# A change to a kernel

A Trainium2 kernel in raw Bass. Each change is traced through the code before it is run; then its result is given, and at the end why.

## The inputs

From the reference program:

~~~python
D_MODEL = 1024
BATCH = 1
SEQ = 512
DEPTH = 1
CHUNK = 64
N_LEFT_CHUNKS = 8
BAND = (N_LEFT_CHUNKS + 1) * CHUNK
A_HEADS = 8
A_HEAD_DIM = 64
A_WIDTH = A_HEADS * A_HEAD_DIM
REL_CLIP = 256
B_HEADS = 8
B_HEAD_DIM = 64
B_WIDTH = B_HEADS * B_HEAD_DIM
IDX_HEADS = 8
IDX_DIM = 32
TOPK_MAX = 256
Q_BLOCK = 128
ROPE_THETA = 500000.0
ROT_DIM_B = B_HEAD_DIM // 4
ROT_DIM_IDX = IDX_DIM // 4
EPS = 1e-6
NEG = -1e30
SPLIT_SIZES = (
    A_WIDTH, A_WIDTH, A_WIDTH, A_WIDTH,
    B_WIDTH, B_HEAD_DIM, B_HEAD_DIM, B_WIDTH,
    IDX_HEADS * IDX_DIM, IDX_DIM, IDX_HEADS,
    D_MODEL, D_MODEL,
)
IN_WIDTH = sum(SPLIT_SIZES)
DEPTH_2 = 2
N_MIXERS = 2
N_LRU_LAYERS = (DEPTH_2 + 1) // 2
N_FOX_LAYERS = DEPTH_2 // 2
LRU_WIDTH = 1536
LRU_BLOCKS = 12
LRU_BLOCK_W = LRU_WIDTH // LRU_BLOCKS
CONV_WIDTH = 4
LRU_C = 8.0
FOX_HEADS = 16
FOX_HEAD_DIM = 64
FOX_WIDTH = FOX_HEADS * FOX_HEAD_DIM
NEG_INF = -1e30
_drawn_inputs = setup_inputs
def setup_inputs(seed=0):
    out = dict(first_inputs(seed))
    for name, value in second_inputs(seed + 1).items():
        if name != "x":
            out[name + "_2"] = value
    return out
def setup_inputs(seed=0):
    import zlib
    import numpy as np
    out = dict(_drawn_inputs(seed))
    spreads = {}
    factors = {'norm_gain': 4.272,
     'b_merge': 8.0,
     'rel_bias': 6.996,
     'lru_ba_2': 35.425,
     'lru_bx_2': 22.708}
    for name, (base, spread) in spreads.items():
        noise = np.random.default_rng([zlib.crc32(name.encode()), seed]).standard_normal(out[name].shape)
        drawn = base * np.exp(spread * noise) if base else spread * noise
        out[name] = __import__('jax').numpy.asarray(drawn.astype(out[name].dtype))
    for name, factor in factors.items():
        out[name] = (out[name] * factor).astype(out[name].dtype)
    return out
~~~

## The kernel

This version passes the check below. Parts that the changes do not touch are left out, as marked.

~~~python
from contextlib import ExitStack
import numpy as np
S, D, P = 512, 1024, 128
KD = D // P
TB = S // P
HD = 64
CH = 64
TOPK = min(256, S // 4)
LRU_T = 12
LRU_G = 3
A_PAIRS, B_PAIRS, F_PAIRS = 4, 4, 8
PAIR_B0 = A_PAIRS
PAIR_F0 = A_PAIRS + B_PAIRS
PAIRS = A_PAIRS + B_PAIRS + F_PAIRS
EPS = 1e-6
BIG = 1e30
NOT_ADMITTED, TAKEN = -1e38, -3e38
EXT = 5 * P
RAW, RING = 2, 4
# ... lines 20 to 30 stand in the diff
    out = {}
    for p in range(first_pair, last_pair):
# ... lines 33 to 43 left out
def make_plan():
    accs, units, widths = [], [], []
    def unit(name, width=KD * P):
        units.append(name)
        widths.append(width)
        return len(units) - 1
    def acc(name, blocks):
        accs.append((name, blocks))
    def whole(name):
        u = unit(name)
        acc(name, [(u, k) for k in range(KD)])
# ... lines 55 to 78 left out
    for t in range(KD):
# ... lines 80 to 82 left out
        acc(("pa", t), [(u, k) for k in range(4)])
        acc(("pb", t), [(u, 4 + k) for k in range(4)])
# ... lines 85 to 109 stand in the diff
        if half == 1:
            acc(("cum", 0), [])
# ... lines 112 to 117 left out
    second = slots_of_heads(PAIR_F0, PAIRS)
    for n in range(2 * PAIR_F0, 2 * PAIRS):
# ... lines 120 to 126 stand in the diff
            last_use[u] = (a, i)
    steps, acc_done, unit_free = 0, {}, {}
# ... lines 129 to 137 left out
        acc_done[name] = steps
    bank, used, turn = {}, [0] * 8, {"two": 0, "six": 0}
# ... lines 140 to 145 left out
        bank[name] = (b, used[b])
# ... lines 147 to 150 left out
PLAN = make_plan()
def build_program(nc, xT, vecs, rel_ext, b_f, consts, rope, wstream, outT):
# ... lines 153 to 158 left out
    units, widths, blocks_of = PLAN["units"], PLAN["widths"], PLAN["blocks"]
    acc_done, unit_free, bank_use = PLAN["acc_done"], PLAN["unit_free"], PLAN["bank"]
    NU = len(units)
    slot, before, ring_order = {}, {}, []
# ... lines 163 to 170 stand in the diff
                before[u] = ring_order[-RING]
# ... lines 172 to 175 left out
    OFF = [0, P, 3 * P, 6 * P]
    NP = 10 * P
    S_PARTS = [(3,), (0, 2), (1,)]
    S_BANK = [0, 1, 0]
    S_COL = {3: 0, 0: 0, 2: P, 1: 0}
    M_COL = {3: 0, 0: 1, 2: 2, 1: 3}
    T_PARTS = [(0,), (1, 3), (2,)]
    T_BANK = [0, 1, 0]
    T_OFF = {0: 0, 1: 4 * P, 3: 7 * P, 2: 8 * P}
    WK = [0, 0, 2 * P, 5 * P, 9 * P]
    ctx = ExitStack()
    with ctx:
        def sb(name, shape, dt):
            return ctx.enter_context(nc.sbuf_tensor(name, shape, dt))
        def sem(name):
            return ctx.enter_context(nc.semaphore(name))
        XH = sb("xn_hi", [P, KD, S], f32r)
        XL = sb("xn_lo", [P, KD, S], f32r)
        wraw = sb("w_raw", [P, RAW, KD * P], f32)
        whi = sb("w_hi", [P, RING, KD * P], f32r)
        wlo = sb("w_lo", [P, RING, KD * P], f32r)
        prob = sb("prob", [P, 2, NP], f32)
        PTH = sb("probT_hi", [P, NP], f32r)
# ... lines 199 to 209 stand in the diff
        rotb = sb("rot_b", [P, P], f32r)
        roti = sb("rot_i", [P, P], f32r)
# ... lines 212 to 222 left out
        def zone(first_kib, spec):
            with ExitStack() as z:
                if first_kib:
                    z.enter_context(nc.sbuf_tensor(f"below_{spec[0][0]}", [P, first_kib * 256], f32))
                return [z.enter_context(nc.sbuf_tensor(*x)) for x in spec]
        QH, QL, KH, KL, VBH, VBL, bias, wk, MB, ROPE = zone(0, [
            ("q_hi", [P, 2, S], f32r), ("q_lo", [P, 2, S], f32r),
            ("k_hi", [P, 2, S], f32r), ("k_lo", [P, 2, S], f32r),
            ("vb_hi", [P, TB, P], f32r), ("vb_lo", [P, TB, P], f32r),
            ("bias", [P, 2, S], f32), ("index_score", [P, WK[4]], f32),
            ("top_mask", [P, NP], bf16), ("rope", [P, 4, S], f32)])
        VH, VL = zone(39, [("va_hi", [P, TB, S], f32r), ("va_lo", [P, TB, S], f32r)])
        YAH, YAL = zone(55, [("ya_hi", [P, 4, S], f32r), ("ya_lo", [P, 4, S], f32r)])
        GA, = zone(72, [("gate_a", [P, KD, S], f32)])
        XT, = zone(55, [("x_in", [P, KD, S], f32)])
        YBH, YBL = zone(39, [("yb_hi", [P, 4, S], f32r), ("yb_lo", [P, 4, S], f32r)])
        MGH, MGL = zone(0, [("merged_hi", [P, KD, S], f32r), ("merged_lo", [P, KD, S], f32r)])
        RES, = zone(72, [("res", [P, KD, S], f32)])
        YLH, YLL = zone(0, [("yl_hi", [P, LRU_T, S], f32r), ("yl_lo", [P, LRU_T, S], f32r)])
# ... lines 242 to 248 stand in the diff
            ("cum_q", [P, 4, S], bf16), ("cum_k", [P, 4, S], bf16),
            ("upto", [P, S], f32)])
        RES2, = zone(16, [("res_back", [P, KD, S], f32)])
        GB = tmp[:, 2:4, :]
        pj = [ctx.enter_context(nc.psum_tensor(f"acc{i}", [P, S], f32)) for i in range(2)]
        sbank = [ctx.enter_context(nc.psum_tensor(f"scores{i}", [P, S], f32)) for i in range(2)]
        tbank = [ctx.enter_context(nc.psum_tensor(f"probT{i}", [P, S], f32)) for i in range(2)]
        obank = [ctx.enter_context(nc.psum_tensor(f"out{i}", [P, S], f32)) for i in range(2)]
# ... lines 257 to 260 left out
        vec_loaded = sem("vec_loaded")
# ... lines 262 to 271 left out
        acc_act = sem("acc_act_read")
# ... lines 273 to 278 left out
        sq_ready = sem("square_ready")
        root_ready = sem("root_ready")
# ... lines 281 to 283 left out
        mult_ready = sem("mult_ready")
# ... lines 285 to 287 left out
        consts_ready = sem("consts_ready")
        w_lo = sem("w_lo_ready")
        xn_f32 = sem("xn_f32_ready")
        xn_lo = sem("xn_lo_ready")
# ... lines 292 to 298 left out
        o_taken = sem("out_taken")
# ... lines 300 to 306 stand in the diff
        xc_lo = sem("conv_lo_ready")
        mult_sq = sem("mult_squared_ready")
# ... lines 309 to 311 left out
        yl_f32 = sem("recurrence_y_ready")
# ... lines 313 to 315 left out
        gemm_steps = sem("gemm_steps")
        index_done = sem("index_scores_done")
# ... lines 318 to 323 stand in the diff
        def bank_of(name):
            return (pj + sbank + tbank + obank)[bank_use[name][0]]
        def freed(name):
            b, use = bank_use[name]
            return acc_free[b], use + 1
        rope_order = [name for name, _ in PLAN["accs"] if name[0].endswith("_rot")]
        rope_number = {(name[0][:-4], name[1]): i for i, name in enumerate(rope_order)}
        def cparts(negative, j):
# ... lines 332 to 338 stand in the diff
                sp.dma_start(XT[:, 2 * i:2 * i + 2, :], xT[:, 2 * i:2 * i + 2, :]).then_inc(x_loaded[i], 16)
# ... lines 340 to 387 left out
        def _(pe):
# ... lines 389 to 393 left out
            def open_bank(name):
                b, use = bank_use[name]
                if use >= 1:
# ... lines 397 to 403 stand in the diff
                if PLAN["last_use"][u] == (PLAN["order"][name], i) or i == len(blocks_of[name]) - 1:
                    last.then_inc(gemm_steps, 1)
            def gemm(name, rhs_hi, rhs_lo, first=0, end=None, ready=None):
                blocks = blocks_of[name]
                end = len(blocks) if end is None else end
                if first == 0:
                    open_bank(name)
                for i in range(first, end):
                    u, b = blocks[i]
                    if i == 0 or blocks[i - 1][0] != u:
                        pe.wait_ge(w_lo, u + 1)
                    if ready is not None:
                        pe.wait_ge(ready[0], ready[1] + i + 1)
                    wh, wl = weights(u, b)
                    last = three(bank_of(name)[:, :], wh, wl, rhs_hi[:, i, :], rhs_lo[:, i, :],
                                 i == 0, i == len(blocks) - 1)
                    close(name, i, last)
# ... lines 421 to 438 left out
            def small_values(name, n, xbase=None):
# ... lines 440 to 452 left out
                last.then_inc(gemm_steps, 1)
            def rotate(name):
                src = (name[0][:-4], name[1])
                rot = roti if src[0] in ("ik", "iq") else rotb
                open_bank(name)
# ... lines 458 to 467 stand in the diff
                if part == 0 and n % 2 == 0:
# ... lines 469 to 534 left out
            def attention(n0, n1, fills, tail):
                for n in range(n0, n1 + 1):
# ... lines 537 to 547 left out
                    for name in names:
                        if name[0].endswith("_rot"):
                            rotate(name)
                        else:
                            gemm(name, XH, XL)
# ... lines 553 to 559 stand in the diff
            for name in (("ik", 0), ("iq", 0), ("iq", 1)):
                gemm(name, XH, XL)
                rotate((name[0] + "_rot", name[1]))
            pe.wait_ge(rope_lo, 3)
            pe.wait_ge(v_lo, TB)
# ... lines 565 to 578 left out
            for t in range(KD):
                if t >= 2:
                    gemm(("zb", t), XH, XL)
                for name, yh, yl, base in ((("pa", t), YAH, YAL, 0), (("pb", t), YBH, YBL, 4)):
                    if t == 0:
                        pe.wait_ge(y_lo, base + 4)
# ... lines 585 to 592 stand in the diff
                    open_bank(name)
                    (u, b), = blocks_of[name]
                    pe.wait_ge(w_lo, u + 1)
                    wh, wl = weights(u, b)
# ... lines 597 to 616 stand in the diff
            pe.wait_ge(ls_ready, 2)
            pe.wait_ge(upto_loaded, 16)
            for kb in range(TB):
                last = mm(bank_of(("cum", 0))[0:16, kb * P:S], sp[:, 5, kb * 16:kb * 16 + 16],
                          upto[:, 0:S - kb * P], start=kb == 0, stop=kb == TB - 1)
            last.then_inc(gemm_steps, 1)
            values(("vf", 1))
            gemm(("q", PAIR_F0), XH, XL)
            gemm(("k", PAIR_F0), XH, XL)
# ... lines 626 to 632 stand in the diff
        def rope_parts(name):
# ... lines 634 to 637 left out
                return KH[:, 1, :], KL[:, 1, :]
# ... lines 639 to 644 stand in the diff
            return VFH, VFL, slice(name[1] * S, name[1] * S + S)
# ... lines 646 to 653 left out
        class Refill:
# ... lines 655 to 663 left out
            def after(self, name):
                while self.next < NU and unit_free.get(before.get(self.next), 0) <= acc_done[name]:
                    self.split(self.next)
                    self.next += 1
# ... lines 668 to 679 stand in the diff
                kind, i = name
                refill.need(name)
                act.wait_ge(gemm_steps, acc_done[name])
                if kind not in ("va", "vf"):
                    ps = bank_of(name)
# ... lines 685 to 694 left out
                elif kind in ("q", "k"):
                    A((QH if kind == "q" else KH)[:, i % 2, :], ps[:, :], ACT.Copy,
                      scale=HD ** -0.5 if kind == "q" else 1.0).then_inc(acc_act, 1)
                elif kind in ("g", "gl"):
                    if kind == "g" and i >= 2:
                        act.wait_ge(o_taken, 2 * i - 2)
                    if kind == "gl" and i >= 2:
# ... lines 702 to 715 stand in the diff
                        act.wait_ge(xc_ready, i - 1)
                        act.wait_ge(mult_sq, i - 1)
                        act.wait_ge(xc_hi, i - 1)
                    A(prob[:, i % 2, 3:3 + S], ps[:, :], ACT.Copy)
                    A(prob[:, i % 2, 640:640 + S], ps[:, :], ACT.Identity, scale=vcol(vec, "conv_w", 4 * i + 3),
                      bias=vcol(vec, "conv_b", i)).then_inc(freed(name)[0], 1)
# ... lines 722 to 737 stand in the diff
                A(rope_parts(name)[0], tmp[:, 2, :], ACT.Copy,
                  scale=HD ** -0.5 if name[0] == "q" else 1.0).then_inc(rope_hi, 1)
# ... lines 740 to 780 left out
            def square(src, t, scale=1.0, into=None):
                if t == 0:
                    A(sq[:, into or 0, :], src, ACT.Square, scale=scale).then_inc(sq_ready, 1)
                else:
                    k = squares[0]
                    A(yt[:, k % 2, :], src, ACT.Square, scale=scale).then_inc(sq_ready, 1)
                    squares[0] += 1
            def normalised(r):
# ... lines 789 to 794 stand in the diff
                if t >= 3:
                    act.wait_ge(sq_used, t - 2)
# ... lines 797 to 803 stand in the diff
            for name in (("ik", 0), ("iq", 0), ("iq", 1)):
# ... lines 805 to 829 left out
            def residual_squares(kind, used, finals=False):
                for t in range(KD):
# ... lines 832 to 834 left out
                    if finals:
# ... lines 836 to 840 left out
                        else:
                            A(yt[:, 0, :], src, ACT.Square).then_inc(sq_ready, 1)
                            A(yt[:, 1, :], src, ACT.Square, scale=vcol(vec, "final1", t)).then_inc(sq_ready, 1)
                    else:
                        if t >= 3:
                            act.wait_ge(sq_used, used + t - 2)
                        square(src, t)
# ... lines 848 to 857 stand in the diff
            def decays(c):
                j = c % LRU_G
                evacuate(("r", c))
                evacuate(("i", c))
                if c >= LRU_G:
                    act.wait_ge(yl_f32, c - LRU_G + 1)
                act.wait_ge(*freed(("r", c)))
                for dst, func, k in ((LA[:, j, :], ACT.Exp, 0), (squared_decay(c), ACT.Exp, 1),
                                     (LV[:, j, :], ACT.Tanh, 2)):
                    last = A(dst, tmp[:, 0, :], func, scale=rate[:, k, c:c + 1], bias=rate[:, k, c:c + 1])
                last.then_inc(decay_ready, 1)
# ... lines 869 to 896 stand in the diff
            A(sp[:, 1, :], sp[:, 1, :], ACT.Exp).then_inc(ls_exp, 1)
# ... lines 898 to 900 left out
            evacuate(("q", PAIR_F0))
# ... lines 902 to 909 stand in the diff
            TS = dve.tensor_scalar
            STT = dve.scalar_tensor_tensor
            own = [0]
            def step(ins):
                own[0] += 1
                ins.then_inc(dve_own, 1)
            def settle():
                dve.wait_ge(dve_own, own[0])
# ... lines 918 to 924 stand in the diff
            def low(dst, src, hi, scale=1.0):
# ... lines 926 to 928 left out
            def evacuate(name):
                kind, i = name
                refill.need(name)
                if name in act_read:
                    dve.wait_ge(acc_act, act_read[name])
                elif kind not in ("va", "vf"):
                    dve.wait_ge(gemm_steps, acc_done[name])
                if kind in ("va", "vf"):
                    vh, vl, cols = values_of(name)
                    first = 0 if kind == "va" else TB * (1 + i)
                    for t in range(TB):
                        dve.wait_ge(v_hi, first + t + 1)
                        low(vl[:, t, cols], tok[t][:, :], vh[:, t, cols]).then_inc(v_lo, 1)
                    refill.after(name)
                    return
                ps, free = bank_of(name), freed(name)[0]
                if kind == "vbiw":
                    both = ps[:, 0:72 * TB].rearrange("p (t n) -> p t n", n=72)
                    low(VBL[:, :, 0:HD], both[:, :, 0:HD], VBH[:, :, 0:HD])
                    low(VBL[:, :, HD:P], both[:, :, 0:HD], VBH[:, :, HD:P])
                    TS(iw[:, :, :], both[:, :, HD:72], 8 ** -0.5 * 32 ** -0.5, None, ALU.mult).then_inc(free, 1)
                elif name in rope_number:
                    cos = ROPE[:, 2 if kind in ("ik", "iq") else 0, :]
                    low(KL[:, 0, :], ps[:, :], KH[:, 0, :])
                    T(tmp[:, 0, :], ps[:, :], cos, ALU.mult).then_inc(free, 1)
                elif kind in ("q", "k"):
                    hi, lo = (QH, QL) if kind == "q" else (KH, KL)
                    low(lo[:, i % 2, :], ps[:, :], hi[:, i % 2, :],
                        HD ** -0.5 if kind == "q" else 1.0).then_inc(free, 1)
                elif kind in ("g", "gl"):
                    STT(sg[:, i % 2, :], sg[:, i % 2, :], 1.0, ps[:, :], ALU.add, ALU.mult).then_inc(free, 1)
                refill.after(name)
# ... lines 961 to 1052 left out
            def normalise(r, src, gain, root):
                def full(t):
                    if t >= 2:
                        dve.wait_ge(xn_lo, KD * r + t - 1)
                    STT(tmp[:, 2 + t % 2, :], src[:, t, :], gain(t), root, ALU.mult, ALU.mult)\
                        .then_inc(xn_f32, 1)
                def part(t):
                    dve.wait_ge(xn_hi, KD * r + t + 1)
                    low(XL[:, t, :], tmp[:, 2 + t % 2, :], XH[:, t, :]).then_inc(xn_lo, 1)
                full(0)
                for t in range(1, KD):
                    full(t)
                    part(t - 1)
                part(KD - 1)
            def log_sigmoid(src, n, dst, count):
# ... lines 1068 to 1087 left out
                STT(dst, p, -2.0, s, ALU.mult, ALU.add).then_inc(ls_ready, 1)
            dve.memset(ones[:, :], 1.0).then_inc(ones_ready, 1)
# ... lines 1090 to 1117 stand in the diff
            for name in (("ik", 0), ("iq", 0), ("iq", 1)):
# ... lines 1119 to 1166 left out
            for t in range(KD):
# ... lines 1168 to 1181 left out
                T(yt[:, t % 2, :], tmp[:, 0, :], tmp[:, 1, :], ALU.add).then_inc(mg_sum, 1)
# ... lines 1183 to 1185 left out
                refill.after(("pb", t))
# ... lines 1187 to 1195 stand in the diff
                        if t > 0:
                            one_square(t, used + t - 1, (buf + t - 1) % 2)
                for t in range(KD):
                    name = (kind, t)
                    refill.need(name)
# ... lines 1201 to 1231 stand in the diff
                xb, xc = prob[:, c % 2, :], prob[:, c % 2, 640:640 + S]
                refill.need(("xb", c))
                dve.wait_ge(*freed(("xb", c)))
                if c >= 2:
                    dve.wait_ge(mult_sq, c - 1)
                tap = lambda i: vcol(vec, "conv_w", 4 * c + i)
                for i in (2, 1):
                    step(STT(xc, xb[:, i:i + S], tap(i), xc, ALU.mult, ALU.add))
# ... lines 1240 to 1245 stand in the diff
                low(PTL[:, cs], xc, PTH[:, cs]).then_inc(xc_lo, 1)
            def decays(c):
                j = c % LRU_G
                refill.need(("i", c))
# ... lines 1250 to 1256 stand in the diff
                STT(lv, squared_decay(c), 1.0, lv, ALU.add, ALU.mult).then_inc(mult_sq, 1)
            def scan(c):
                j = c % LRU_G
                dve.wait_ge(mult_ready, c // LRU_G + 1)
                step(T(LX[:, j, :], LX[:, j, :], LV[:, j, :], ALU.mult))
                settle()
                step(dve.tensor_tensor_scan(LV[:, j, :], LA[:, j, :], LX[:, j, :], 0.0, ALU.mult, ALU.add))
                settle()
                dve.wait_ge(*freed(("gl", c)))
                STT(yt[:, c % 2, :], sg[:, c % 2, :], 0.5, LV[:, j, :], ALU.mult, ALU.mult).then_inc(yl_f32, 1)
            def yl_parts(c):
                tiles_y[0] += 1
# ... lines 1269 to 1298 stand in the diff
                last = T(sp[:, 0, t * 16:t * 16 + 16], bank_of(("f", 0))[:, t * 16:t * 16 + 16], bfb[:, :], ALU.add)
            last.then_inc(freed(("f", 0))[0], 1)
            dve.wait_ge(*freed(("f", 0)))
# ... lines 1302 to 1316 left out
            last.then_inc(cum_split, 1)
            evacuate(("vf", 1))
            evacuate(("q", PAIR_F0))
            evacuate(("k", PAIR_F0))
# ... lines 1321 to 1330 stand in the diff
    con[:, 0:P] = np.eye(P)
# ... lines 1332 to 1349 left out
def pack(w_in, w_a, w_b, w_out, lru_in, wa, wx, lru_out, fox_in, fox_out):
    stream = np.zeros((len(PLAN["units"]), P, KD * P), np.float32)
    def columns(w, c0, n, k0=0, k1=None):
        part = w[k0 * P:(w.shape[0] if k1 is None else k1 * P), c0:c0 + n]
        return part.reshape(-1, P, n).transpose(1, 0, 2).reshape(P, -1)
    lout = np.concatenate([columns(lru_out, t * P, P) for t in range(KD)], axis=1)
    for u, (kind, i) in enumerate(PLAN["units"]):
# ... lines 1357 to 1371 left out
        elif kind in ("q", "k", "g") and i < PAIR_B0:
            part = columns(w_in, {"q": 0, "k": 512, "g": 1536}[kind] + i * P, P)
        elif kind in ("q", "g") and i < PAIR_F0:
            part = columns(w_in, {"q": 2048, "g": 2688}[kind] + (i - PAIR_B0) * P, P)
        elif kind in ("q", "k", "g"):
            part = columns(fox_in, {"q": 0, "k": 1024, "g": 3072}[kind] + (i - PAIR_F0) * P, P)
        elif kind == "branch":
            part = np.concatenate([columns(w_a, i * P, P), columns(w_b, i * P, P)], axis=1)
# ... lines 1380 to 1387 stand in the diff
            part = columns(lru_in, LRU_T * P + i * P, P)
# ... lines 1389 to 1392 left out
        elif kind in ("vf0", "vf1"):
# ... lines 1394 to 1398 left out
def kernel(**inputs):
# ... lines 1400 to 1402 left out
    a = {k: np.asarray(v) for k, v in inputs.items()}
# ... lines 1404 to 1413 stand in the diff
        "xT": a["x"][0].T.reshape(KD, P, S).transpose(1, 0, 2),
# ... lines 1415 to 1432 left out
~~~

## The check

Each version is built for the chip and then run in the instruction-level simulator with its race detector on. The run must end, and the outputs must be finite and agree with the reference within bounds. A version can fail by a data race, a semaphore race, a deadlock, NaN or inf, wrong values, a read of memory that it has not written, or a refusal by the build. The simulator fills memory that was never written with NaN and refuses most reads of bytes that still belong to an earlier tile. The race detector takes semaphore waits and drains, with what follows from them, as order. Queue order serves between TensorE's matmuls and transposes, except in the row-tile case below; on another engine it does not order a compute instruction's write after an earlier compute instruction's read, whatever the distance. It also counts as data races, when nothing orders them, two engines on one PSUM bank and 32-partition quadrant, reads included; two matmuls from different row tiles of one tiling mode into one bank and quadrant; and two Pool instructions in which different Q7 cores both read or both write the same 16 partitions, the cores being counted from each operand's start partition. A wait on an engine's compute instruction covers its earlier compute instructions. Most reads of SBUF or PSUM bytes last written under another tensor's name are refused, padding included.

## Change 1, to the kernel above

~~~diff
--- before.py
+++ after.py
@@ -20,11 +20,12 @@
 VEC = {}
 _at = 0
 for _name, _n in (("gain1", KD), ("final1", KD), ("gain2", KD), ("gain3", KD), ("final2", KD),
-                  ("bma", KD), ("bmb", KD), ("conv_w", 4 * LRU_T), ("conv_b", LRU_T),
-                  ("ba", LRU_T), ("bx", LRU_T), ("ap", LRU_T)):
+                  ("conv_w", 4 * LRU_T), ("conv_b", LRU_T),
+                  ("bma", KD), ("bmb", KD), ("ba", LRU_T), ("bx", LRU_T), ("ap", LRU_T)):
     VEC[_name] = _at
     _at += _n
 NVEC = _at
+HALVED = slice(VEC["bma"], VEC["ap"])
 CON = {"ident": 0, "rot_b": 128, "rot_i": 256, "tri": 384, "half": 512, "upto": 640}
 NCON = 640 + S
 def slots_of_heads(first_pair, last_pair):
@@ -85,25 +86,20 @@
     for t in range(KD):
         whole(("wout", t))
     acc(("ssq", 1), [])
-    acc(("ssq", 2), [])
-    for g in range(LRU_T // LRU_G):
-        w = unit(("wax", g), 2 * LRU_G * P)
-        def ri(j):
-            acc(("r", LRU_G * g + j), [(w, 2 * j)])
-            acc(("i", LRU_G * g + j), [(w, 2 * j + 1)])
-        whole(("xb", LRU_G * g))
-        whole(("xb", LRU_G * g + 1))
-        ri(0)
-        whole(("xb", LRU_G * g + 2))
-        ri(1)
-        whole(("gl", LRU_G * g))
-        ri(2)
-        whole(("gl", LRU_G * g + 1))
-        whole(("gl", LRU_G * g + 2))
+    whole(("xb", 0))
+    for c in range(LRU_T):
+        if c + 1 < LRU_T:
+            whole(("xb", c + 1))
+        w = unit(("wax", c), 2 * P)
+        acc(("r", c), [(w, 0)])
+        acc(("i", c), [(w, 1)])
+        if c >= 1:
+            whole(("gl", c - 1))
+    whole(("gl", LRU_T - 1))
     lo = [unit(("lout", j)) for j in range(LRU_T)]
     for t in range(KD):
         acc(("lo", t), [(lo[(LRU_T * t + k) // KD], (LRU_T * t + k) % KD) for k in range(LRU_T)])
-    acc(("ssq", 3), [])
+    acc(("ssq", 2), [])
     u = unit(("f", 0), KD * 16)
     acc(("f", 0), [(u, k) for k in range(KD)])
     for half in range(2):
@@ -120,7 +116,7 @@
         fill(second[n])
     for t in range(KD):
         whole(("fo", t))
-    acc(("ssq", 4), [])
+    acc(("ssq", 3), [])
     last_use = {}
     for a, (_, blocks) in enumerate(accs):
         for i, (u, _) in enumerate(blocks):
@@ -163,8 +159,8 @@
     for u, name in enumerate(units):
         if name[0] == "wax":
             slot[u] = None
-            if name[1] > 0:
-                before[u] = units.index(("wax", name[1] - 1))
+            if name[1] >= LRU_G:
+                before[u] = units.index(("wax", name[1] - LRU_G))
         else:
             slot[u] = len(ring_order) % RING
             if len(ring_order) >= RING:
@@ -199,11 +195,14 @@
         PTL = sb("probT_lo", [P, NP], f32r)
         tmp = sb("tmp", [P, 4, S], f32)
         sq = prob[:, 1, 0:2 * S].rearrange("p (a b) -> p a b", a=2)
-        rstd = sb("rstd", [P, 2, S], f32)
+        diag = sb("diag", [P, S], f32)
+        decay2 = sb("decay_squared", [P, S], f32)
+        mean = sb("mean_square", [P, 2 * TB], f32)
+        root = sb("row_factor", [P, 4, 2 * TB], f32)
         sg = sb("gate", [P, 2, S], f32)
         yt = sb("y_f32", [P, 2, S], f32)
         vec = sb("vec", [P, NVEC], f32)
-        hvec = sb("half_vec", [P, NVEC], f32)
+        hvec = sb("half_vec", [P, HALVED.stop - HALVED.start], f32)
         g12 = sb("gain12", [P, KD], f32)
         ident = sb("ident", [P, P], f32)
         ones = sb("ones", [P, P], f32)
@@ -242,7 +241,7 @@
         LA, LX, LV, WAXH, WAXL = zone(48, [
             ("decay", [P, LRU_G, S], f32), ("gated_x", [P, LRU_G, S], f32),
             ("mult", [P, LRU_G, S], f32),
-            ("wax_hi", [P, 2 * LRU_G * P], f32r), ("wax_lo", [P, 2 * LRU_G * P], f32r)])
+            ("wax_hi", [P, LRU_G, 2 * P], f32r), ("wax_lo", [P, LRU_G, 2 * P], f32r)])
         VFH, VFL, YFH, YFL, CQ, CK, upto = zone(16, [
             ("vf_hi", [P, TB, 2 * S], f32r), ("vf_lo", [P, TB, 2 * S], f32r),
             ("yf_hi", [P, KD, S], f32r), ("yf_lo", [P, KD, S], f32r),
@@ -300,7 +299,7 @@
         y_lo = sem("y_lo_ready")
         sq_used = sem("square_used")
         var_ready = sem("var_ready")
-        rstd2_ready = sem("rstd2_ready")
+        diag_ready = sem("diag_ready")
         mg_sum = sem("merged_sum_ready")
         mg_lo = sem("merged_lo_ready")
         xc_ready = sem("conv_ready")
@@ -318,6 +317,7 @@
         s_done = sem("scores_done")
         t_done = sem("transpose_done")
         o_done = sem("out_done")
+        factor_ready = sem("factor_ready")
         bias_ready = sem("bias_ready")
         cum_ones = sem("cum_ones_ready")
         block = ctx.enter_context(nc.Block())
@@ -332,7 +332,7 @@
             at = (3 * negative + j) * S // 2
             return prob[0:16, :, :].rearrange("h a b -> h (a b)")[:, at:at + S // 2].bitcast(bf16)
         def squared_decay(c):
-            return tmp[:, 3, :] if c % 2 == 0 else rstd[:, 1, :]
+            return tmp[:, 3, :] if c % 2 == 0 else decay2[:, :]
         @block.sync
         def _(sp):
             for i in range(4):
@@ -397,7 +397,8 @@
                     pe.wait_ge(acc_free[b], use)
             def weights(u, b):
                 if slot[u] is None:
-                    return WAXH[:, b * P:b * P + P], WAXL[:, b * P:b * P + P]
+                    c = units[u][1] % LRU_G
+                    return WAXH[:, c, b * P:b * P + P], WAXL[:, c, b * P:b * P + P]
                 return whi[:, slot[u], b * P:b * P + P], wlo[:, slot[u], b * P:b * P + P]
             def close(name, i, last):
                 u = blocks_of[name][i][0]
@@ -458,10 +459,21 @@
                 pe.wait_ge(*freed(src))
                 mm(bank_of(name)[:, :], rot[:, :], KH[:, 0, :], start=True, stop=False)
                 mm(bank_of(name)[:, :], rot[:, :], KL[:, 0, :], start=False, stop=True).then_inc(gemm_steps, 1)
-            def sum_squares(name, src, count):
+            def sum_squares(name, count, sums=1):
                 open_bank(name)
                 pe.wait_ge(sq_used, count)
-                mm(bank_of(name)[:, :], ones[:, :], src, start=True, stop=True).then_inc(gemm_steps, 1)
+                for j in range(sums):
+                    for t in range(TB):
+                        o = TB * j + t
+                        last = mm(bank_of(name)[:, o:o + 1], sq[:, j, t * P:t * P + P], ones[:, 0:1],
+                                  start=True, stop=True)
+                last.then_inc(gemm_steps, 1)
+            def broadcast(n, dst):
+                pe.wait_ge(diag_ready, n)
+                for t in range(TB):
+                    ts = slice(t * P, t * P + P)
+                    last = mm(dst[:, ts], ones[:, :], diag[:, ts], start=True, stop=True)
+                last.then_inc(factor_ready, 1)
             def scores(n, part):
                 pair, r0 = n // 2, HD * (n % 2)
                 rows = slice(r0, r0 + HD)
@@ -553,7 +565,8 @@
                     if n > n0:
                         outputs(n - 1)
             pe.wait_ge(ones_ready, 1)
-            sum_squares(("ssq", 0), sq[:, 0, :], KD - 1)
+            sum_squares(("ssq", 0), KD - 1)
+            broadcast(1, obank[1])
             values(("va", 0))
             small_values(("vbiw", 0), 72)
             pe.wait_ge(consts_ready, 1)
@@ -585,8 +598,8 @@
                     gemm(name, yh, yl)
             for t in range(KD):
                 gemm(("wout", t), MGH, MGL, ready=(mg_lo, 0) if t == 0 else None)
-            sum_squares(("ssq", 1), sq[:, 0, :], 3 * (KD - 1))
-            sum_squares(("ssq", 2), sq[:, 1, :], 3 * (KD - 1))
+            sum_squares(("ssq", 1), 3 * (KD - 1), 2)
+            broadcast(2, obank[1])
             def gate_inputs(c):
                 pe.wait_ge(xc_lo, c + 1)
                 for name in (("r", c), ("i", c)):
@@ -597,20 +610,19 @@
                     cs = slice((c % 2) * S, (c % 2) * S + S)
                     last = three(bank_of(name)[:, :], wh, wl, PTH[:, cs], PTL[:, cs], True, True)
                     close(name, 0, last)
-            for g in range(LRU_T // LRU_G):
-                c = LRU_G * g
-                gemm(("xb", c), XH, XL, ready=(xn_lo, KD) if g == 0 else None)
-                gemm(("xb", c + 1), XH, XL)
+            gemm(("xb", 0), XH, XL, ready=(xn_lo, KD))
+            for c in range(LRU_T):
+                if c + 1 < LRU_T:
+                    gemm(("xb", c + 1), XH, XL)
                 gate_inputs(c)
-                gemm(("xb", c + 2), XH, XL)
-                gate_inputs(c + 1)
-                gemm(("gl", c), XH, XL)
-                gate_inputs(c + 2)
-                gemm(("gl", c + 1), XH, XL)
-                gemm(("gl", c + 2), XH, XL)
+                if c >= 1:
+                    gemm(("gl", c - 1), XH, XL)
+            gemm(("gl", LRU_T - 1), XH, XL)
+            broadcast(3, obank[0])
             for t in range(KD):
                 gemm(("lo", t), YLH, YLL, ready=(y_lo, 8) if t == 0 else None)
-            sum_squares(("ssq", 3), sq[:, 0, :], 4 * (KD - 1))
+            sum_squares(("ssq", 2), 4 * (KD - 1))
+            broadcast(4, obank[1])
             small_values(("f", 0), 16, 2 * KD)
             values(("vf", 0))
             open_bank(("cum", 0))
@@ -626,7 +638,8 @@
             attention(2 * PAIR_F0, 2 * PAIRS, slots_of_heads(PAIR_F0, PAIRS), [])
             for t in range(KD):
                 gemm(("fo", t), YFH, YFL, ready=(y_lo, 8 + LRU_T) if t == 0 else None)
-            sum_squares(("ssq", 4), sq[:, 0, :], 5 * (KD - 1))
+            sum_squares(("ssq", 3), 5 * (KD - 1))
+            broadcast(5, obank[1])
         act_kinds = ("vbiw", "ik", "iq", "kb", "q", "k", "g", "gl")
         act_order = [name for name, _ in PLAN["accs"] if name[0] in act_kinds]
         act_read = {name: i + 1 for i, name in enumerate(act_order)}
@@ -639,6 +652,9 @@
             return QH[:, i % 2, :], QL[:, i % 2, :]
         def vcol(tensor, name, i):
             return tensor[:, VEC[name] + i:VEC[name] + i + 1]
+        def halved(name, i):
+            c = VEC[name] - HALVED.start + i
+            return hvec[:, c:c + 1]
         def values_of(name):
             if name[0] == "va":
                 return VH, VL, slice(0, S)
@@ -668,12 +684,13 @@
         @block.scalar
         def _(act):
             act.dma_start(vec[:, :], vecs).then_inc(vec_loaded, 16)
+            act.dma_start(ident[:, :], consts[:, 0:P]).then_inc(vec_loaded, 16)
             A = act.activation
             def split(u):
                 act.wait_ge(w_loaded[u % RAW], 16 * (u // RAW + 1))
                 if u in before:
                     act.wait_ge(gemm_steps, unit_free[before[u]])
-                dst = WAXH[:, :] if slot[u] is None else whi[:, slot[u], 0:widths[u]]
+                dst = WAXH[:, units[u][1] % LRU_G, :] if slot[u] is None else whi[:, slot[u], 0:widths[u]]
                 A(dst, wraw[:, u % RAW, 0:widths[u]], ACT.Copy).then_inc(w_hi, 1)
             refill = Refill(split)
             def evacuate(name):
@@ -702,14 +719,14 @@
                         act.wait_ge(yl_f32, i - 1)
                     A(sg[:, i % 2, :], ps[:, :], ACT.Tanh, scale=0.5).then_inc(acc_act, 1)
                 elif kind == "za":
-                    A(GA[:, i, :], ps[:, :], ACT.Tanh, scale=0.5, bias=vcol(hvec, "bma", i))\
+                    A(GA[:, i, :], ps[:, :], ACT.Tanh, scale=0.5, bias=halved("bma", i))\
                         .then_inc(freed(name)[0], 1)
                 elif kind == "zb":
                     if i == 0:
                         act.wait_ge(rope_lo, 8)
                     if i >= 2:
                         act.wait_ge(mg_sum, i - 1)
-                    A(GB[:, i % 2, :], ps[:, :], ACT.Tanh, scale=0.5, bias=vcol(hvec, "bmb", i))\
+                    A(GB[:, i % 2, :], ps[:, :], ACT.Tanh, scale=0.5, bias=halved("bmb", i))\
                         .then_inc(freed(name)[0], 1)
                 elif kind == "xb":
                     if i >= 2:
@@ -722,16 +739,15 @@
                 elif kind == "r":
                     if i >= 1:
                         act.wait_ge(decay_ready, i)
-                    else:
-                        act.wait_ge(root_ready, 3)
-                    A(tmp[:, 0, :], ps[:, :], ACT.Tanh, scale=0.5, bias=vcol(hvec, "ba", i))\
+                    A(tmp[:, 0, :], ps[:, :], ACT.Tanh, scale=0.5, bias=halved("ba", i))\
                         .then_inc(freed(name)[0], 1)
                 elif kind == "i":
                     if i >= 2:
                         act.wait_ge(mult_sq, i - 1)
-                    A(tmp[:, 1 + i % 2, :], ps[:, :], ACT.Tanh, scale=0.5, bias=vcol(hvec, "bx", i))\
+                    A(tmp[:, 1 + i % 2, :], ps[:, :], ACT.Tanh, scale=0.5, bias=halved("bx", i))\
                         .then_inc(freed(name)[0], 1)
-                refill.after(name)
+                if kind != "r" and kind != "i":
+                    refill.after(name)
             def rotated(name):
                 r = rope_number[name]
                 act.wait_ge(rope_sum, r + 1)
@@ -789,6 +805,8 @@
                 for t in range(KD):
                     act.wait_ge(xn_f32, KD * r + t + 1)
                     A(XH[:, t, :], tmp[:, 2 + t % 2, :], ACT.Copy).then_inc(xn_hi, 1)
+            def roots(norm, n):
+                A(root[:, norm, 0:n], mean[:, 0:n], ACT.Sqrt).then_inc(root_ready, 1)
             for t in range(KD):
                 if t % 2 == 0:
                     act.wait_ge(x_loaded[t // 2], 16)
@@ -797,7 +815,7 @@
                 square(XT[:, t, :], t)
             refill.upto(RAW - 1)
             act.wait_ge(var_ready, 1)
-            A(rstd[:, 0, :], tmp[:, 3, :], ACT.Sqrt).then_inc(root_ready, 1)
+            roots(0, TB)
             normalised(0)
             evacuate(("va", 0))
             evacuate(("vbiw", 0))
@@ -848,10 +866,8 @@
                     refill.after((kind, t))
             residual_squares("wout", KD - 1, finals=True)
             act.wait_ge(var_ready, 2)
-            A(rstd[:, 1, :], tmp[:, 1, :], ACT.Sqrt).then_inc(root_ready, 1)
+            roots(1, 2 * TB)
             normalised(1)
-            act.wait_ge(var_ready, 3)
-            A(rstd[:, 0, :], tmp[:, 0, :], ACT.Sqrt).then_inc(root_ready, 1)
             def conv_parts(c):
                 act.wait_ge(xc_ready, c + 1)
                 A(PTH[:, (c % 2) * S:(c % 2) * S + S], prob[:, c % 2, 640:640 + S], ACT.Copy).then_inc(xc_hi, 1)
@@ -869,28 +885,30 @@
             def yl_parts(c):
                 act.wait_ge(yl_f32, c + 1)
                 A(YLH[:, c, :], yt[:, c % 2, :], ACT.Copy).then_inc(y_hi, 1)
-            for g in range(LRU_T // LRU_G):
-                c = LRU_G * g
-                evacuate(("xb", c))
-                conv_parts(c)
-                evacuate(("xb", c + 1))
-                conv_parts(c + 1)
+            evacuate(("xb", 0))
+            conv_parts(0)
+            for c in range(LRU_T):
+                if c + 1 < LRU_T:
+                    evacuate(("xb", c + 1))
                 decays(c)
-                evacuate(("xb", c + 2))
-                conv_parts(c + 2)
-                decays(c + 1)
-                evacuate(("gl", c))
-                decays(c + 2)
-                act.wait_ge(mult_sq, c + LRU_G)
-                A(LV[:, :, :], LV[:, :, :], ACT.Sqrt, scale=0.25).then_inc(mult_ready, 1)
-                evacuate(("gl", c + 1))
-                yl_parts(c)
-                evacuate(("gl", c + 2))
-                yl_parts(c + 1)
-                yl_parts(c + 2)
+                if c % LRU_G == LRU_G - 1:
+                    act.wait_ge(mult_sq, c + 1)
+                    A(LV[:, :, :], LV[:, :, :], ACT.Sqrt, scale=0.25).then_inc(mult_ready, 1)
+                if c + 1 < LRU_T:
+                    conv_parts(c + 1)
+                refill.after(("i", c))
+                if c >= 1:
+                    evacuate(("gl", c - 1))
+                if c % LRU_G == LRU_G - 1:
+                    yl_parts(c - 2)
+                    yl_parts(c - 1)
+                elif c % LRU_G == 0 and c > 0:
+                    yl_parts(c - 1)
+            evacuate(("gl", LRU_T - 1))
+            yl_parts(LRU_T - 1)
             residual_squares("lo", 3 * (KD - 1))
-            act.wait_ge(var_ready, 4)
-            A(rstd[:, 0, :], tmp[:, 0, :], ACT.Sqrt).then_inc(root_ready, 1)
+            act.wait_ge(var_ready, 3)
+            roots(2, TB)
             normalised(2)
             refill.need(("f", 0))
             act.wait_ge(ls_arg, 2)
@@ -902,8 +920,8 @@
             evacuate(("k", PAIR_F0))
             attention(2 * PAIR_F0, 2 * PAIRS, slots_of_heads(PAIR_F0, PAIRS), [])
             residual_squares("fo", 4 * (KD - 1))
-            act.wait_ge(var_ready, 5)
-            A(rstd[:, 0, :], tmp[:, 0, :], ACT.Sqrt).then_inc(root_ready, 1)
+            act.wait_ge(var_ready, 4)
+            roots(3, TB)
         @block.vector
         def _(dve):
             T = dve.tensor_tensor
@@ -918,7 +936,8 @@
             def split(u):
                 dve.wait_ge(w_hi, u + 1)
                 raw = wraw[:, u % RAW, 0:widths[u]]
-                hi, lo = ((WAXH[:, :], WAXL[:, :]) if slot[u] is None else
+                c = units[u][1] % LRU_G
+                hi, lo = ((WAXH[:, c, :], WAXL[:, c, :]) if slot[u] is None else
                           (whi[:, slot[u], 0:widths[u]], wlo[:, slot[u], 0:widths[u]]))
                 T(lo, raw, hi, ALU.subtract).then_inc(w_lo, 1)
             refill = Refill(split)
@@ -1090,28 +1109,33 @@
             for t in range(1, KD):
                 dve.wait_ge(sq_ready, t + 1)
                 one_square(t, t - 1, (t - 1) % 2)
-            def inverse_variance(name, dst):
+            def row_factors(norm, name):
                 dve.wait_ge(gemm_steps, acc_done[name])
-                TS(dst, bank_of(name)[:, :], 1.0 / D, EPS, ALU.mult, ALU.add).then_inc(freed(name)[0], 1)
+                TS(mean[:, 0:TB], bank_of(name)[:, 0:TB], 1.0 / D, EPS, ALU.mult, ALU.add)\
+                    .then_inc(freed(name)[0], 1)
                 dve.wait_ge(*freed(name))
-                return dve.reciprocal(dst, dst)
-            inverse_variance(("ssq", 0), tmp[:, 3, :]).then_inc(var_ready, 1)
+                dve.reciprocal(mean[:, 0:TB], mean[:, 0:TB]).then_inc(var_ready, 1)
+                dve.wait_ge(root_ready, norm + 1)
+                diagonals(root[:, norm, 0:TB])
+            def diagonals(factors):
+                for t in range(TB):
+                    last = TS(diag[:, t * P:t * P + P], ident[:, :], factors[:, t:t + 1], None, ALU.mult)
+                last.then_inc(diag_ready, 1)
+            dve.wait_ge(vec_loaded, 32)
+            row_factors(0, ("ssq", 0))
             refill.upto(RAW - 1)
-            dve.wait_ge(vec_loaded, 16)
-            dve.wait_ge(root_ready, 1)
-            normalise(0, XT, lambda t: vcol(vec, "gain1", t), rstd[:, 0, :])
+            dve.wait_ge(factor_ready, 1)
+            normalise(0, XT, lambda t: vcol(vec, "gain1", t), obank[1][:, :])
             dve.wait_ge(const_loaded, 48)
             con = lambda name, n=P: wk[:, CON[name]:CON[name] + n]
-            step(dve.tensor_copy(ident[:, :], con("ident")))
             dve.tensor_copy(rotb[:, :], con("rot_b"))
             dve.tensor_copy(roti[:, :], con("rot_i"))
             dve.tensor_copy(tri[:, :], con("tri"))
             dve.tensor_copy(MB[:, 0:P], con("half"))
-            settle()
             TS(idbig[:, :], ident[:, :], BIG, None, ALU.mult)
             step(T(g12[:, :], vec[:, VEC["final1"]:VEC["final1"] + KD],
                    vec[:, VEC["gain2"]:VEC["gain2"] + KD], ALU.mult))
-            TS(hvec[:, :], vec[:, :], 0.5, None, ALU.mult).then_inc(consts_ready, 1)
+            TS(hvec[:, :], vec[:, HALVED], 0.5, None, ALU.mult).then_inc(consts_ready, 1)
             dve.wait_ge(consts_ready, 1)
             evacuate(("va", 0))
             evacuate(("vbiw", 0))
@@ -1187,9 +1211,10 @@
             def residual(kind, res, ready, used, buf, double=False):
                 def squares(t):
                     if double:
-                        dve.wait_ge(sq_ready, ready + 2 * t + 2)
                         if t > 0:
+                            dve.wait_ge(sq_ready, ready + 2 * t + 1)
                             one_square(t, used + 2 * t - 2, 0, 0)
+                            dve.wait_ge(sq_ready, ready + 2 * t + 2)
                             one_square(t, used + 2 * t - 1, 1, 1)
                     else:
                         dve.wait_ge(sq_ready, ready + t + 1)
@@ -1201,31 +1226,28 @@
                     if kind == "wout":
                         dve.wait_ge(res_loaded[t], 16)
                     elif kind == "lo":
-                        step(STT(res[:, t, :], res[:, t, :], vcol(vec, "final1", t), rstd[:, 0, :],
+                        step(STT(res[:, t, :], res[:, t, :], vcol(vec, "final1", t), obank[0][:, :],
                                  ALU.mult, ALU.mult))
                         settle()
                     dve.wait_ge(gemm_steps, acc_done[name])
                     T(res[:, t, :], bank_of(name)[:, :], res[:, t, :], ALU.add).then_inc(freed(name)[0], 1)
-                    if t > 0:
-                        squares(t - 1)
+                    squares(t)
                     refill.after(name)
-                squares(KD - 1)
             residual("wout", RES, KD, KD - 1, 0, double=True)
-            dve.wait_ge(gemm_steps, acc_done[("ssq", 1)])
-            TS(tmp[:, 0, :], bank_of(("ssq", 1))[:, :], 1.0 / D, EPS, ALU.mult, ALU.add)\
-                .then_inc(freed(("ssq", 1))[0], 1)
-            dve.wait_ge(*freed(("ssq", 1)))
-            step(TS(tmp[:, 1, :], tmp[:, 0, :], EPS, None, ALU.mult))
-            two = ("ssq", 2)
-            dve.wait_ge(gemm_steps, acc_done[two])
+            one = ("ssq", 1)
+            dve.wait_ge(gemm_steps, acc_done[one])
+            step(TS(mean[:, 0:TB], bank_of(one)[:, 0:TB], 1.0 / D, EPS, ALU.mult, ALU.add))
             settle()
-            STT(tmp[:, 1, :], bank_of(two)[:, :], 1.0 / D, tmp[:, 1, :], ALU.mult, ALU.add)\
-                .then_inc(freed(two)[0], 1)
-            dve.wait_ge(*freed(two))
-            dve.reciprocal(tmp[:, 1, :], tmp[:, 1, :]).then_inc(var_ready, 1)
-            dve.reciprocal(tmp[:, 0, :], tmp[:, 0, :]).then_inc(var_ready, 1)
+            step(TS(mean[:, TB:2 * TB], mean[:, 0:TB], EPS, None, ALU.mult))
+            settle()
+            STT(mean[:, TB:2 * TB], bank_of(one)[:, TB:2 * TB], 1.0 / D, mean[:, TB:2 * TB],
+                ALU.mult, ALU.add).then_inc(freed(one)[0], 1)
+            dve.wait_ge(*freed(one))
+            dve.reciprocal(mean[:, :], mean[:, :]).then_inc(var_ready, 1)
             dve.wait_ge(root_ready, 2)
-            normalise(1, RES, lambda t: g12[:, t:t + 1], rstd[:, 1, :])
+            diagonals(root[:, 1, TB:2 * TB])
+            dve.wait_ge(factor_ready, 2)
+            normalise(1, RES, lambda t: g12[:, t:t + 1], obank[1][:, :])
             step(dve.memset(prob[:, :, 0:3], 0.0))
             settle()
             def convolve(c):
@@ -1240,6 +1262,8 @@
                     settle()
                 STT(xc, xb[:, 0:S], tap(0), xc, ALU.mult, ALU.add).then_inc(xc_ready, 1)
                 refill.after(("xb", c))
+            def conv_part(c):
+                xc = prob[:, c % 2, 640:640 + S]
                 dve.wait_ge(xc_ready, c + 1)
                 dve.wait_ge(xc_hi, c + 1)
                 cs = slice((c % 2) * S, (c % 2) * S + S)
@@ -1250,7 +1274,6 @@
                 settle()
                 dve.wait_ge(*freed(("i", c)))
                 STT(LX[:, j, :], tmp[:, 1 + c % 2, :], 1.0, prob[:, c % 2, 640:640 + S], ALU.add, ALU.mult)
-                refill.after(("i", c))
             def squared_mult(c):
                 dve.wait_ge(decay_ready, c + 1)
                 lv = LV[:, c % LRU_G, :]
@@ -1269,30 +1292,37 @@
                 dve.wait_ge(yl_f32, c + 1)
                 dve.wait_ge(y_hi, tiles_y[0])
                 low(YLL[:, c, :], yt[:, c % 2, :], YLH[:, c, :]).then_inc(y_lo, 1)
-            for g in range(LRU_T // LRU_G):
-                c = LRU_G * g
-                convolve(c)
-                convolve(c + 1)
+            convolve(0)
+            conv_part(0)
+            for c in range(LRU_T):
+                if c + 1 < LRU_T:
+                    convolve(c + 1)
                 decays(c)
                 squared_mult(c)
-                convolve(c + 2)
-                decays(c + 1)
-                squared_mult(c + 1)
-                evacuate(("gl", c))
-                decays(c + 2)
-                squared_mult(c + 2)
-                scan(c)
-                evacuate(("gl", c + 1))
-                yl_parts(c)
-                scan(c + 1)
-                evacuate(("gl", c + 2))
-                yl_parts(c + 1)
-                scan(c + 2)
-                yl_parts(c + 2)
+                if c + 1 < LRU_T:
+                    conv_part(c + 1)
+                refill.after(("i", c))
+                if c % LRU_G == LRU_G - 1:
+                    scan(c - 2)
+                if c >= 1:
+                    evacuate(("gl", c - 1))
+                if c % LRU_G == LRU_G - 1:
+                    scan(c - 1)
+                    yl_parts(c - 2)
+                    yl_parts(c - 1)
+                elif c % LRU_G == 0 and c > 0:
+                    scan(c - 1)
+                    yl_parts(c - 1)
+                if c == 1:
+                    diagonals(root[:, 1, 0:TB])
+            evacuate(("gl", LRU_T - 1))
+            scan(LRU_T - 1)
+            yl_parts(LRU_T - 1)
+            dve.wait_ge(factor_ready, 3)
             residual("lo", RES, 3 * KD, 3 * (KD - 1), KD - 1)
-            inverse_variance(("ssq", 3), tmp[:, 0, :]).then_inc(var_ready, 1)
-            dve.wait_ge(root_ready, 4)
-            normalise(2, RES, lambda t: vcol(vec, "gain3", t), rstd[:, 0, :])
+            row_factors(2, ("ssq", 2))
+            dve.wait_ge(factor_ready, 4)
+            normalise(2, RES, lambda t: vcol(vec, "gain3", t), obank[1][:, :])
             refill.need(("f", 0))
             dve.wait_ge(gemm_steps, acc_done[("f", 0)])
             for t in range(TB):
@@ -1321,10 +1351,10 @@
             attention(2 * PAIR_F0, 2 * PAIRS, slots_of_heads(PAIR_F0, PAIRS), [], lambda n: None)
             dve.wait_ge(res_back, 16)
             residual("fo", RES2, 4 * KD, 4 * (KD - 1), 2 * (KD - 1))
-            inverse_variance(("ssq", 4), tmp[:, 0, :]).then_inc(var_ready, 1)
-            dve.wait_ge(root_ready, 5)
+            row_factors(3, ("ssq", 3))
+            dve.wait_ge(factor_ready, 5)
             for t in range(KD):
-                STT(RES2[:, t, :], RES2[:, t, :], vcol(vec, "final2", t), rstd[:, 0, :], ALU.mult, ALU.mult)\
+                STT(RES2[:, t, :], RES2[:, t, :], vcol(vec, "final2", t), obank[1][:, :], ALU.mult, ALU.mult)\
                     .then_inc(out_ready, 1)
 def constants():
     con = np.zeros((P, NCON), np.float32)
@@ -1380,8 +1410,7 @@
         elif kind == "wout":
             part = columns(w_out, i * P, P)
         elif kind == "wax":
-            both = [w[LRU_G * i + j] for j in range(LRU_G) for w in (wa, wx)]
-            part = np.concatenate(both, axis=1)
+            part = np.concatenate([wa[i], wx[i]], axis=1)
         elif kind == "xb":
             part = columns(lru_in, i * P, P)
         elif kind == "gl":
@@ -1404,10 +1433,10 @@
     tiles = lambda v: v.reshape(-1, P).T
     vecs = np.concatenate([
         tiles(a["norm_gain"][0]), tiles(a["final_norm_gain"]), tiles(a["norm_g_2"][0]),
-        tiles(a["norm_g_2"][1]), tiles(a["final_g_2"]), tiles(a["b_merge"][0, 0]),
-        tiles(a["b_merge"][0, 1]),
+        tiles(a["norm_g_2"][1]), tiles(a["final_g_2"]),
         a["lru_conv_w_2"][0].reshape(4, LRU_T, P).transpose(2, 1, 0).reshape(P, 4 * LRU_T),
-        tiles(a["lru_conv_b_2"][0]), tiles(a["lru_ba_2"][0]), tiles(a["lru_bx_2"][0]),
+        tiles(a["lru_conv_b_2"][0]), tiles(a["b_merge"][0, 0]), tiles(a["b_merge"][0, 1]),
+        tiles(a["lru_ba_2"][0]), tiles(a["lru_bx_2"][0]),
         tiles(a["lru_a_param_2"][0])], axis=1)
     con, tables = constants()
     arrays = {
~~~

### Trace

1. Hunks in diff order.
 - `VEC` reordered; `HALVED` = bma..bx.
 - Plan: `ssq` 2 folded into 1 and the rest renumbered; LRU order becomes xb(c+1), r(c), i(c), gl(c-1), with one `wax` unit per block.
 - `before` for wax steps back `LRU_G`.
 - SBUF: `rstd` goes; `diag`, `decay2`, `mean`, `root` come; `hvec` shrinks; WAXH/WAXL become [P,3,256].
 - Semaphores: `diag_ready` replaces `rstd2_ready`; `factor_ready` is new.
 - PE: `sum_squares` yields per-token columns; `broadcast` writes obank[0] or obank[1].
 - ACT: a second DMA on `vec_loaded`; `halved`; `roots`; new LRU loop.
 - DVE: `row_factors`, `diagonals`, `residual` without its one-tile lag, `conv_part`, new loop.
 - Packing follows.

2. Layout. `vecs` now concatenates gains, final2, conv_w, conv_b, b_merge 0 and 1, ba, bx, ap, the order of `VEC`. `HALVED` spans 8+8+12+12 = 40 columns, and `halved` subtracts its start. wax packs `[wa[i], wx[i]]`, with r reading block 0 and i block 1. SBUF loses 4096 bytes of rstd and 448 of hvec, and gains 4096+32+128; it shrinks.

3. Is the column sum right? `mm(out[:, o:o+1], sq[:, j, tP:tP+P], ones[:, 0:1])` gives out[m] = sum over k of sq[k, tP+m], token tP+m. Each matmul has start=True in one bank. The Trainium skill on PSUM says the first matmul clears written bits, not data, so earlier columns keep their sums. With `sums=2`, columns 0..3 hold the plain sum and 4..7 the weighted one, matching `mean[:, 0:TB]` and `mean[:, TB:2*TB]`.
 Broadcast: diag[k, tP+n] = ident[k,n]*factor[k,t]; ones.T @ diag puts token tP+n's factor on every partition. That is the former rstd layout. `normalise` reads one PSUM input and one SBUF input, legal for VectorE.

4. Semaphore counts. `diagonals` runs at row_factors(0), after wout, at c == 1, row_factors(2), row_factors(3): 1..5. PE calls broadcast 1..5 in that order. `factor_ready` waits are 1, 2, 3, 4, 5. `roots` raises root_ready to 1..4; DVE waits norm+1 = 1, then 2, 3, 4. var_ready is 1..4, once each.
 Can diag be overwritten while PE reads it? Diagonals 2 to 5 each follow a DVE wait for the previous factor_ready. `mean` is rewritten only after root_ready shows ACT's read over.

5. `ident` is loaded by ACT's queue onto `vec_loaded`, shared with vec. DVE waits 32, the sum of both, before the first `diagonals`; a partial mix cannot satisfy that. PE reaches ident through consts_ready. No printed wait at 16 remains; other waits would lie in left-out lines.

6. Do obank writes collide? Broadcast 2 and 5 follow attention's DVE reads through diag_ready; 3 writes obank[0] before residual("lo") reads it; 4 writes obank[1]. The map giving ordinary accumulators their banks (lines 140 to 145) and `tok` are left out. Its turn names, "two" and "six", fit accumulators staying off obank but do not prove it. This remains the one place not settled in print.

7. Residual. `squares(t)` now follows T(t) at once. DVE waits ACT's square of tile t; ACT needs freed(t), just raised, and sq_used from tile t-2 or t-1, already issued. At t = 0 of the double case there is no wait, but t = 1 waits ready+3 and ready+4, covering the first two squares. sq_used reaches 7, 21, 28, 35: PE's 7, 3*7, 4*7, 5*7. Refills come after the squares on both engines, so raw slots turn over in step.

8. LRU loop, first trips. PE: xb0, xb1, r0, i0, xb2, r1, i1, gl0. DVE: convolve(0), conv_part(0), convolve(1), decays(0), squared_mult(0), conv_part(1). ACT: xb0, conv_parts(0), xb1, decays(0), conv_parts(1). xc_lo = 1 before r0 and 2 before r1; neither needs a later item.
 Does conv_parts(c+1) overwrite PTH still read by gate c-1? ACT has evacuated i(c), whose gemm_steps covers gate c-1; PTL follows through xc_hi.
 xb(c+1) overwrites prob slot c-1 after mult_sq = c, which covers decays(c-1) and conv_part(c-1). The removed `root_ready, 3` guarded ACT's own read of tmp[:, 0, :], which no longer exists.

9. Group turn. At c = 2, ACT waits mult_sq 3, takes the root, raises mult_ready, then conv_parts(3), gl1, yl_parts 0 and 1. DVE has issued mult_sq 3 before conv_part(3), so the order is free of a cycle. scan(0) uses gl0, evacuated at c = 1; scan(1) follows gl1. At c = 3, decays needs yl_f32 1, met; c = 5 needs yl_f32 3, from scan(2) at c = 3. gl4 at c = 5 needs yl_f32 3, met. yt slot 0 is rewritten by scan(2) after yl_parts(0); convolve and scan `settle` between order the read. At c = 11, scans 9 and 10 run inside, 11 after gl11.

10. wax slots. wax(3) replaces wax(0) after unit_free of i0. The first fill at 66..72 KiB overlays ya_lo, but units before it wait on wout matmuls, later than every pa. Refill order on ACT and DVE is xb(c+1), i(c), gl(c-1) alike, so no split waits on one that the other engine reaches only afterwards. `units[u][1] % LRU_G` runs for every unit in DVE's split; printed names carry integers.

11. Forecast. The loop, counts and algebra close. The riskiest new access is broadcast 1 into obank[1], read through normalise(0) while PE starts values; `xn_lo`, raised after those reads, would close it for a consumer needing all eight tiles, and separate banks otherwise. The left-out bank map carries the remaining risk. A pass is expected.

Verdict before the run: it passes the check (chance of passing: 79 in 100).

### Result

The version failed with a data race.

~~~text
PsumBankConflict: PSUM bank conflict (core 0): PE WRITE(out0) and the earlier Activation READ(out0) both use PSUM bank 6, partitions 0-31, and nothing orders them: the earlier instruction is Activation instruction #470 and engine PE is only synchronized with Activation instructions through #461.
Prior Instruction I-7281 : ACT Activation wait:S[recurrence_y_ready]>=9 out=[dt.float32@gate_set:[[1024, 128], [1, 512]]] in=[dt.float32@out0_set:[[512, 128], [1, 512]], 0, 0.5, 0] func=ActivationFunctionType.Tanh  update:S[acc_act_read]++1
Current Instruction I-3836 :  PE Matmult wait:S[diag_ready]>=3 out=[dt.float32@out0_set:[[512, 128], [1, 128]]] in=[dt.float32@diag_set:[[512, 128], [1, 128]], dt.float32@ones_set:[[128, 128], [1, 128]]] start_tensor_calc=True stop_tensor_calc=True tile_size=(128, 128) tile_position=(0, 0) 
~~~

## Trying a fix

The current instruction is PE's first matmul of `broadcast(3, obank[0])`, after `diag_ready` 3. The earlier one is ACT #470: a Tanh, scale 0.5, into `gate`, waiting `yl_f32` 9 = i - 1, so gl10. Hence ordinary accumulators use out0, bank 6. `diagonals` raises `diag_ready` to 3 at c == 1, long before gl10, and `broadcast` never calls `open_bank`. Moreover, `residual("lo")` reads out0 through eight tiles while `lo` accumulators likely rotate into it. A repair can give broadcast 3 an owned, counted bank and release it after one copy; if they do, waiting for gl10 alone would leave the second collision. A `("ssq", 4)` accumulator does that, with spent `diag` holding the copy. Broadcasts 2, 4 and 5 follow DVE's closing reads through `diag_ready`; 1 precedes the projections.

~~~diff
--- before.py
+++ after.py
@@ -97,4 +97,5 @@
             whole(("gl", c - 1))
     whole(("gl", LRU_T - 1))
+    acc(("ssq", 4), [])
     lo = [unit(("lout", j)) for j in range(LRU_T)]
     for t in range(KD):
@@ -469,10 +470,10 @@
                                   start=True, stop=True)
                 last.then_inc(gemm_steps, 1)
-            def broadcast(n, dst):
+            def broadcast(n, dst, done=factor_ready):
                 pe.wait_ge(diag_ready, n)
                 for t in range(TB):
                     ts = slice(t * P, t * P + P)
                     last = mm(dst[:, ts], ones[:, :], diag[:, ts], start=True, stop=True)
-                last.then_inc(factor_ready, 1)
+                last.then_inc(done, 1)
             def scores(n, part):
                 pair, r0 = n // 2, HD * (n % 2)
@@ -619,5 +620,6 @@
                     gemm(("gl", c - 1), XH, XL)
             gemm(("gl", LRU_T - 1), XH, XL)
-            broadcast(3, obank[0])
+            open_bank(("ssq", 4))
+            broadcast(3, bank_of(("ssq", 4)), gemm_steps)
             for t in range(KD):
                 gemm(("lo", t), YLH, YLL, ready=(y_lo, 8) if t == 0 else None)
@@ -1227,5 +1229,5 @@
                         dve.wait_ge(res_loaded[t], 16)
                     elif kind == "lo":
-                        step(STT(res[:, t, :], res[:, t, :], vcol(vec, "final1", t), obank[0][:, :],
+                        step(STT(res[:, t, :], res[:, t, :], vcol(vec, "final1", t), diag[:, :],
                                  ALU.mult, ALU.mult))
                         settle()
@@ -1319,8 +1321,10 @@
             scan(LRU_T - 1)
             yl_parts(LRU_T - 1)
-            dve.wait_ge(factor_ready, 3)
+            dve.wait_ge(gemm_steps, acc_done[("ssq", 4)])
+            dve.tensor_copy(diag[:, :], bank_of(("ssq", 4))[:, :]).then_inc(freed(("ssq", 4))[0], 1)
+            dve.wait_ge(*freed(("ssq", 4)))
             residual("lo", RES, 3 * KD, 3 * (KD - 1), KD - 1)
             row_factors(2, ("ssq", 2))
-            dve.wait_ge(factor_ready, 4)
+            dve.wait_ge(factor_ready, 3)
             normalise(2, RES, lambda t: vcol(vec, "gain3", t), obank[1][:, :])
             refill.need(("f", 0))
@@ -1353,5 +1357,5 @@
             residual("fo", RES2, 4 * KD, 4 * (KD - 1), 2 * (KD - 1))
             row_factors(3, ("ssq", 3))
-            dve.wait_ge(factor_ready, 5)
+            dve.wait_ge(factor_ready, 4)
             for t in range(KD):
                 STT(RES2[:, t, :], RES2[:, t, :], vcol(vec, "final2", t), obank[1][:, :], ALU.mult, ALU.mult)\
~~~

`open_bank` now orders broadcast 3 after the bank's last reader, and the copy's increment orders the bank's next writer. The copy follows PE's reads of `diag`, and `settle` precedes its rewrite. `factor_ready` now counts broadcasts 1, 2, 4, 5 as 1 to 4. The added accumulator likely restores the original bank rotation from `lo` onward. Remaining risks are left-out plan code that treats `ssq` numbers specially, and bank 7 during `normalise(2)`. A pass is likelier than not. Chance of passing: 81 in 100.

The patched version passed the check.

The pass bears out that broadcast 3 lacked an order after its bank's last readers; the patched version was not run on a chip. Which bank `("ssq", 4)` receives is decided in left-out lines, so the pass does not show whether the write stays in out0 or moves to another counted bank; `open_bank` orders it in either case. "waiting for gl10 alone would leave the second collision" is unproven: no run showed one, and the `lo` rotation is a guess at left-out lines. Unless it holds, the copy into `diag` and the bank's release add order beyond the need. The direct PSUM read of this factor is given up either way.

## Why change 1 failed

The deciding rule, one engine at a time per bank and quadrant unless ordered, comes from the check and the Trainium skill's PSUM page, which reports a PE write against a ScalarE read as `PSUM_COLLISION`. Before the change the factor stayed in SBUF, in `rstd`, and `open_bank` guarded the sums. If the accesses overlap on the chip, the run can end with that error and wrong data.

The trace in hindsight. Step 6 went wrong. It said of broadcast 3 only that it "writes obank[0] before residual("lo") reads it", and that the turn names "fit accumulators staying off obank". It looked forward to the consumer and not back to the bank's previous owner.

The printed `bank_of` indexes `(pj + sbank + tbank + obank)`, `used` has eight entries, and "two" plus "six" makes eight, so ordinary accumulators could land in `obank`. That was reason to look for a wait on the bank. Step 4 had itself placed the third `diag_ready` count at c == 1, while `gl` 10 is evacuated at c = 11.

Step 11 then named broadcast 1 as the riskiest access. Broadcasts 2, 4 and 5 wait for diagonals made from the sums of squares just before them; the third waits for diagonals made at c == 1, many accumulators earlier.

To carry over. When a change makes a matmul write a fixed PSUM bank without the allocator's `open_bank`, find the bank's last accumulator and check that the write is ordered after its readers, above all where the only semaphore waited on was raised much earlier. Check also that the bank's next write is ordered after the readers of the new one.
